# A change to a kernel

A Trainium2 kernel in raw Bass. Each change is traced through the code before it is run; then its result is given, and at the end why.

## The inputs

From the reference program:

~~~python
D_MODEL = 1024
BATCH = 1
SEQ = 512
DEPTH = 1
MEM_LEN = 256
RMS_EPS = 1e-6
SB_HEADS = 16
SB_HEAD_DIM = 64
SB_WIDTH = SB_HEADS * SB_HEAD_DIM
SB_BLOCK = 128
CONV_WIDTH = D_MODEL
CONV_K = 3
IN_COLS = 3 * SB_WIDTH + 3 * CONV_WIDTH + 2 * D_MODEL
IN_SPLITS = (SB_WIDTH, 2 * SB_WIDTH, 3 * SB_WIDTH,
             3 * SB_WIDTH + CONV_WIDTH, 3 * SB_WIDTH + 2 * CONV_WIDTH, 3 * SB_WIDTH + 3 * CONV_WIDTH,
             3 * SB_WIDTH + 3 * CONV_WIDTH + D_MODEL)
XATTN_HEADS = 4
XATTN_HEAD_DIM = D_MODEL // XATTN_HEADS
PEER_HEADS = 8
PEER_N_KEYS = 128
PEER_N_EXPERTS = PEER_N_KEYS * PEER_N_KEYS
PEER_KEY_DIM = 256
PEER_HALF = PEER_KEY_DIM // 2
PEER_TOPK = 16
PEER_TOKEN_CHUNK = 128
kernel_name = "hybrid_sb_shortconv_xmem_peer"
_drawn_inputs = setup_inputs
def setup_inputs(seed: int = 0) -> dict:
    key = jax.random.key(seed)
    ks = jax.random.split(key, 24)
    def w(k, shape, fan_in):
        return jax.random.normal(k, shape, jnp.float32) * (fan_in ** -0.5)
    def gain(k, shape):
        return 1.0 + 0.02 * jax.random.normal(k, shape, jnp.float32)
    L = DEPTH
    return {
        "x": jax.random.normal(ks[0], (BATCH, SEQ, D_MODEL), jnp.float32),
        "mem": jax.random.normal(ks[1], (BATCH, MEM_LEN, D_MODEL), jnp.float32),
        "norm_mix": gain(ks[2], (L, D_MODEL)),
        "w_in": w(ks[3], (L, D_MODEL, IN_COLS), D_MODEL),
        "conv_w": w(ks[4], (L, CONV_K, CONV_WIDTH), CONV_K),
        "w_branch_attn": w(ks[5], (L, SB_WIDTH, D_MODEL), SB_WIDTH),
        "w_branch_conv": w(ks[6], (L, CONV_WIDTH, D_MODEL), CONV_WIDTH),
        "w_out": w(ks[7], (L, D_MODEL, D_MODEL), D_MODEL),
        "norm_xattn": gain(ks[8], (L, D_MODEL)),
        "norm_mem": gain(ks[9], (L, D_MODEL)),
        "xattn_wq": w(ks[10], (L, D_MODEL, XATTN_HEADS * XATTN_HEAD_DIM), D_MODEL),
        "xattn_wk": w(ks[11], (L, D_MODEL, XATTN_HEADS * XATTN_HEAD_DIM), D_MODEL),
        "xattn_wv": w(ks[12], (L, D_MODEL, XATTN_HEADS * XATTN_HEAD_DIM), D_MODEL),
        "xattn_wo": w(ks[13], (L, XATTN_HEADS * XATTN_HEAD_DIM, D_MODEL), XATTN_HEADS * XATTN_HEAD_DIM),
        "norm_ffn": gain(ks[14], (L, D_MODEL)),
        "peer_w_query": w(ks[15], (L, D_MODEL, PEER_HEADS * PEER_KEY_DIM), D_MODEL),
        "peer_sub_keys": w(ks[16], (L, PEER_HEADS, 2, PEER_N_KEYS, PEER_HALF), PEER_HALF),
        "peer_u": w(ks[17], (L, PEER_N_EXPERTS, D_MODEL), D_MODEL),
        "peer_v": w(ks[18], (L, PEER_N_EXPERTS, D_MODEL), PEER_HEADS),
        "norm_final": gain(ks[19], (D_MODEL,)),
    }
def setup_inputs(seed=0):
    import zlib
    import numpy as np
    out = dict(_drawn_inputs(seed))
    spreads = {}
    factors = {'norm_xattn': 8.0, 'norm_mem': 6.338, 'norm_final': 8.047, 'norm_ffn': 8.0}
    for name, (base, spread) in spreads.items():
        noise = np.random.default_rng([zlib.crc32(name.encode()), seed]).standard_normal(out[name].shape)
        drawn = base * np.exp(spread * noise) if base else spread * noise
        out[name] = __import__('jax').numpy.asarray(drawn.astype(out[name].dtype))
    for name, factor in factors.items():
        out[name] = (out[name] * factor).astype(out[name].dtype)
    return out
~~~

## The kernel

This version passes the check below. Parts that the changes do not touch are left out, as marked.

~~~python
from contextlib import ExitStack
import concourse.bass as bass
from concourse import mybir
F32 = mybir.dt.float32
U32 = mybir.dt.uint32
F32R = mybir.dt.float32r
ALU = mybir.AluOpType
ACT = mybir.ActivationFunctionType
AX = mybir.AxisListType
P = 128
BANK = 512
EPS = 1e-6
GELU_C = 2.0 * 0.7978845608028654
GELU_FLOOR = -50.0
LOWEST = -3.0e38
KB = 1024
def build_trunk(nc, x, mem, norm_mix, w_in, conv_w, w_branch_attn, w_branch_conv, w_out,
                norm_xattn, norm_mem, xattn_wq, xattn_wk, xattn_wv, xattn_wo,
                norm_ffn, peer_w_query, peer_sub_keys, peer_u, peer_v, norm_final, out):
    D = x.shape[2]
    SEQ = x.shape[1]
    M = mem.shape[1]
    KT = D // P
    TT = SEQ // P
    SBH, DH = 16, 64
    XH, XD = 4, D // 4
    PH, NK, TOPK = peer_sub_keys.shape[1], peer_sub_keys.shape[3], 16
    CONVK = conv_w.shape[1]
    NROW = 3 * KT + CONVK * KT
    NQ = 2 * PH
    HT = 2
    HN = HT * P
    assert SBH * DH == D and (KT, TT, M // P, NK, TOPK, PH) == (8, 4, 2, 128, 16, 8)
    XSCALE = float(XD) ** -0.5
    def attention_units(h):
        units = [(kind, h, 0) for kind in ("z", "exln", "max", "hi", "lo")]
        for hd in range(SBH):
            more = hd + 1 < SBH
            if more:
                units.append(("z", h, hd + 1))
            if hd:
                units.append(("y", h, hd - 1))
            units.append(("c", h, hd))
            if more:
                units.append(("exln", h, hd + 1))
            units += [("cj", h, n) for n in range(3 * hd // 2, 3 * (hd + 1) // 2)]
            if more:
                units.append(("max", h, hd + 1))
            units.append(("wexp", h, hd))
            if more:
                units += [("hi", h, hd + 1), ("lo", h, hd + 1)]
            units += [("taken", h, n) for n in range(3 * hd // 2, 3 * (hd + 1) // 2)]
            if hd:
                units.append(("yout", h, hd - 1))
        return units + [("y", h, SBH - 1), ("yout", h, SBH - 1)]
    def front_units(h):
        units = [("param", h, 0)] if h == 0 else []
        units += [("n1", h, i) for i in range(HT)]
        units += [("q", h, p) for p in range(4)] + [("k", h, p) for p in range(4)]
        units += [("v", h, c) for c in range(2)]
        if h == 0:
            units += [("keys", h, n) for n in range(4)] + [("memn", h, i) for i in range(2)]
        units += attention_units(h)
        for p in range(4):
            units += [(kind, h, 2 * p + b) for kind in ("gc", "ga", "wc", "wa") for b in range(2)]
        units += [("wo", h, c) for c in range(2)]
        if h == 0:
            units += [("xk", h, p) for p in range(4)]
        units += [("n2", h, i) for i in range(HT)]
        units += [("xq", h, p) for p in range(4)]
        units += [("s", h, 0)]
        if h == 0:
            units += [("xv", h, 0)]
        units += [("s", h, 1)]
        if h == 0:
            units += [("xv", h, 1)]
        units += [("p", h, i) for i in range(HT)] + [("o", h, m) for m in range(KT)]
        units += [("xo", h, c) for c in range(2)] + [("n3", h, i) for i in range(HT)]
        units += [("pq", h, j) for j in range(PH + 1)]
        return units
    FRONT = [front_units(h) for h in range(2)]
    def jobs_of(kind, n):
        if kind == "pq":
            return 2 * (n < PH) + (n > 0)
        return {"param": 1, "n1": 2, "q": 2, "k": 2, "v": 2, "keys": 1, "memn": 2, "cj": 1, "gc": 1, "ga": 1, "wc": 1,
                "wa": 1, "wo": 2, "xk": 2, "n2": 2, "xq": 2, "s": 2, "xv": 2, "p": 2, "o": 1, "xo": 2,
                "n3": 2}.get(kind, 0)
    NJB, JB0 = 3, 5
    JOB = {}
    count = 0
    for unit in FRONT[0] + FRONT[1]:
        JOB[unit] = count
        count += jobs_of(unit[0], unit[2])
    NJOBS = count
    RS = 6
    COLQ, COLK, COLV, COLX, COLB, COLC, COLGA, COLGC = (KT * n for n in range(8))
    w_in2 = w_in[0]
    PAIRED = {"q": (w_in2, COLQ), "k": (w_in2, COLK), "xk": (xattn_wk[0], 0), "xq": (xattn_wq[0], 0),
              "pq": (peer_w_query[0], 0)}
    SINGLE = {"gc": (w_in2, COLGC), "ga": (w_in2, COLGA), "wc": (w_branch_conv[0], 0), "wa": (w_branch_attn[0], 0)}
    BY_TOKENS = {"v": (w_in2, COLV), "wo": (w_out[0], 0), "xv": (xattn_wv[0], 0), "xo": (xattn_wo[0], 0)}
    LOADS = []
    CHUNK = {}
    def feature_loads(w2, col, closes):
        for a in range(2):
            LOADS.append((w2.rearrange("(k p) n -> p k n", p=P)[:, 4 * a:4 * a + 4, P * col:P * col + 2 * P], closes))
    def token_loads(w2, col, closes):
        for a in range(4):
            LOADS.append((w2.rearrange("(k p) n -> p k n", p=P)[:, 2 * a:2 * a + 2, P * col:P * col + BANK], closes))
    for unit in FRONT[0] + FRONT[1]:
        kind, h, n = unit
        CHUNK[unit] = len(LOADS)
        if kind in PAIRED and not (kind == "pq" and n == PH):
            feature_loads(PAIRED[kind][0], PAIRED[kind][1] + 2 * n, JOB[unit] + 1)
        elif kind in SINGLE:
            if n % 2 == 0:
                feature_loads(SINGLE[kind][0], SINGLE[kind][1] + n, JOB[(kind, h, n + 1)])
            else:
                CHUNK[unit] = CHUNK[(kind, h, n - 1)]
        elif kind == "cj":
            if n % 2 == 0:
                feature_loads(w_in2, (COLX, COLC, COLB)[n % 6 // 2] + 2 * (n // 6), JOB[(kind, h, n + 1)])
            else:
                CHUNK[unit] = CHUNK[(kind, h, n - 1)]
        elif kind in BY_TOKENS:
            token_loads(BY_TOKENS[kind][0], BY_TOKENS[kind][1] + 4 * n, JOB[unit] + 1)
    STEPS = TT * PH * TOPK
    HSTEPS = STEPS // 2
    GROUPS = TT * PH
    HG = GROUPS // 2
    URING, VRING, DRING, GRING, IRING = 8, 6, 8, 4, 8
    CHUNKS, BLOCKS = 64, 128
    def spread(first, last, count):
        return [HSTEPS + first + n * (last - first) // count for n in range(count)]
    T_SLOT = HSTEPS + 8
    CH_SLOT = spread(12, 46, 32) + spread(142, 170, 32)
    BLK_SLOT = spread(48, 140, 64) + spread(171, 264, 64)
    V_SLOT = spread(24, 46, 22) + spread(48, 141, 14) + spread(142, 170, 88) + spread(171, 280, 132)
    V_AHEAD, DIAG_AHEAD = 4, 2
    END = V_SLOT[-1] + 1
    ADD_SLOT = HSTEPS + 141
    FIN_SLOT = {2: HSTEPS + 225}
    V_OF, DIAG_OF, PAIR_OF = {}, {}, {}
    for m, slot in enumerate(V_SLOT):
        V_OF.setdefault(slot + V_AHEAD, []).append(m)
        DIAG_OF.setdefault(slot - DIAG_AHEAD, []).append(m)
        if m % 2:
            PAIR_OF.setdefault(slot, []).append(m - 1)
    def group(g):
        return (g // 2, g % 2, 0) if g < HG else ((g - HG) % PH, (g - HG) // PH, 1)
    COST = {"n1": 1, "q": 7, "k": 7, "v": 7, "z": 1, "c": 2, "y": 2, "cj": 3.5, "gc": 3.5, "ga": 3.5, "wc": 3.5,
            "wa": 3.5, "wo": 7, "n2": 2, "xq": 7, "s": 3, "p": 2, "o": 1, "xo": 7, "n3": 2, "pq": 7.5}
    S_FIRST, S_LAST = 26, 253
    total = sum(COST.get(unit[0], 0) for unit in FRONT[1])
    SLOT = {}
    seen = 0
    for unit in FRONT[1]:
        SLOT[unit] = S_FIRST + int((S_LAST - S_FIRST) * seen / total)
        seen += COST.get(unit[0], 0)
    with ExitStack() as ctx:
        base = nc.sbuf_base
        base += -base % 32
        def at(name, shape, kb, dt=F32):
            return nc.alloc_sbuf_tensor_at(name, shape, dt, offset=base + int(kb * KB))
        def sem(name):
            return ctx.enter_context(nc.semaphore(name))
        hbuf = at("hbuf", [P, TT, D], 0)
        u_rows = at("u_rows", [P, URING, D], 16)
        mem_tok = at("mem_tok", [P, 2, D], 16)
        memT = at("memT", [P, KT, M], 24)
        keys_raw = at("keys_raw", [P, NQ, P], 32)
        mem_nb = at("mem_nb", [P, 2, D], 40)
        sc1 = at("sc1", [P, HT, PH, 2, NK], 48)
        rows = at("rows", [NROW, P], 48)
        xn1 = at("xn1", [P, HT, D], 64)
        v_rows = at("v_rows", [P, VRING, D], 48)
        kT = at("kT", [P, KT, SEQ], 72)
        sc2 = at("sc2", [P, HT, PH, 2, NK], 72)
        vbuf = at("vbuf", [P, TT, D], 88)
        xn2 = at("xn2", [P, HT, D], 88)
        g_ffn = at("g_ffn", [P, D], 96)
        hot_a = at("hot_a", [P, 16, P], 96)
        g_fin = at("g_fin", [P, D], 96)
        spb = at("spb", [P, 896], 104)
        sp_hi = at("sp_hi", [P, 896], 107.5, F32R)
        sp_lo = at("sp_lo", [P, 896], 111, F32R)
        wbuf = at("wbuf", [P, 896], 114.5)
        cxs = at("cxs", [P, 2, HN], 118)
        ytap = at("ytap", [P, 2, HN], 120)
        merged = at("merged", [P, KT, HN], 104)
        sgc = at("sgc", [P, 4, HN], 112)
        sga = at("sga", [P, 4, HN], 116)
        xnb = at("xnb", [P, HT, D], 104)
        probs_tok = at("probs_tok", [P, HT, D], 108)
        q3 = at("q3", [P, 4, HN], 116)
        d_rows = at("d_rows", [P, 4, D], 104)
        e1T = at("e1T", [P, HT, P], 120)
        e2T = at("e2T", [P, HT, P], 121)
        yconv = at("yconv", [P, KT, HN], 122)
        probsT = at("probsT", [P, 2, XH, HN], 122)
        diag = at("diag", [P, DRING, P // 2], 122)
        ident64 = at("ident64", [P, P // 2], 125)
        hot_b = at("hot_b", [P, 2, 8, 64], 126)
        memk = at("memk", [P, KT, M], 130)
        memv = at("memv", [P, 2, D], 138)
        keysT = at("keysT", [P, NQ, NK], 146)
        wring = at("wring", [P, RS, KB], 154)
        xT = at("xT", [P, KT, HN], 178)
        qT = at("qT", [P, KT, HN], 186)
        gates = at("gates", [P, 64, HN], 130)
        small = [194.0]
        def tiny(name, shape, dt=F32):
            words = 1
            for s in shape[1:]:
                words *= s
            t = at(name, shape, small[0], dt)
            small[0] += (4 * words + -4 * words % 32) / KB
            return t
        ident = tiny("ident", [P, P])
        iota_a = at("iota_a", [P, P], small[0])
        iota_b = at("iota_b", [P, P], small[0] + 0.5)
        wT = at("wT", [P, HT, P], small[0] + 1)
        ident_r = tiny("ident_r", [P, P], F32R)
        ntri = tiny("ntri", [P, P], F32R)
        nones_r = tiny("nones_r", [P, P], F32R)
        nmask_r = tiny("nmask_r", [P, P], F32R)
        wgt = at("wgt", [P, HG, TOPK], small[0])
        u_pad = tiny("u_pad", [P, 2, HN + CONVK - 1])
        cols = tiny("cols", [P, NROW])
# ... lines 230 to 259 left out
        ps = ctx.enter_context(nc.psum_tensor("ps", [P, 8, BANK], F32))
# ... lines 261 to 320 left out
        def bank(job):
            return ps[:, JB0 + job % NJB, :]
        def wait_free(eng, job):
            if job >= NJB:
                eng.wait_ge(bank_free[job % NJB], job // NJB)
        def wait_job(eng, job):
            eng.wait_ge(bank_done[job % NJB], job // NJB + 1)
        def wait_taken(eng, job):
            eng.wait_ge(bank_free[job % NJB], job // NJB + 1)
        def done(job):
            return bank_done[job % NJB]
        def free(job):
            return bank_free[job % NJB]
        def wait_load(eng, n):
            eng.wait_ge(w_ready[n % RS], 16 * (n // RS + 1))
        def key_tiles(h):
            return 2 * h + 2
        def width(h, t):
            return HN if t <= 2 * h else P
        def span(h):
            return 256 * (2 * h + 1) + P
        def zbuf(h, hd):
            b = 2 * (hd % 2)
            if h == 0:
                return ps[:, b, 0:span(0)]
            return ps[:, b:b + 2, :].rearrange("p a n -> p (a n)")[:, 0:span(1)]
        def zcols(hd, t, lo, n):
            o = 256 * t + lo
            return ps[:, 2 * (hd % 2) + o // BANK, o % BANK:o % BANK + n]
        NORM = {}
        for h in range(2):
            for i in range(HT):
                for n, kind in enumerate(("n1", "n2", "n3", "fin")):
                    NORM[(kind, h, i)] = None
        order_of_norms = [u for u in FRONT[0] + FRONT[1] if u[0] in ("n1", "n2", "n3", "memn")]
        order_of_norms += [("fin", 1, 0), ("fin", 0, 0), ("fin", 0, 1), ("fin", 1, 1)]
        for n, u in enumerate(order_of_norms):
            NORM[u] = n
        XN = {u: n for n, u in enumerate([u for u in order_of_norms if u[0] in ("n1", "n2", "memn")])}
        SIG = {u: n for n, u in enumerate([u for u in FRONT[0] + FRONT[1] if u[0] in ("gc", "ga")])}
        def head(h, hd):
            return SBH * h + hd
        def experts_of(g):
            return idx2[:, g - HG, :] if g >= HG else idx[:, g % IRING, :]
        @block.sync
        def _(sp):
            def load(n):
                src, _ = LOADS[n]
                if n >= RS:
                    wait_job(sp, LOADS[n - RS][1])
                k, cols_n = src.shape[1], src.shape[2]
                sp.dma_start(wring[:, n % RS, :].rearrange("p (k n) -> p k n", k=k), src).then_inc(w_ready[n % RS], 16)
            for i in range(HT):
                sp.dma_start(hbuf[:, i, :], x[0, P * i:P * (i + 1), :]).then_inc(x_in[i], 16)
            for n in range(RS):
                load(n)
            sp.dma_start(g_ffn[:, :], norm_ffn[0].partition_broadcast(P)).then_inc(gffn_in, 16)
            sp.dma_start(mem_tok[:, :, :], mem[0].rearrange("(i p) d -> p i d", p=P)).then_inc(mem_in, 16)
            for i in range(HT, TT):
                sp.dma_start(hbuf[:, i, :], x[0, P * i:P * (i + 1), :]).then_inc(x_in[i], 16)
            again = CHUNK[("xq", 1, 0)]
            for n in range(RS, len(LOADS)):
# ... lines 383 to 396 left out
            for n, t in enumerate((2, 0, 1, 3)):
                sp.wait_ge(fin_done, n + 1)
                sp.dma_start(out[0, P * t:P * (t + 1), :], hbuf[:, t, :]).then_inc(out_done, 16)
            sp.wait_ge(out_done, 16 * TT)
        @block.gpsimd
# ... lines 402 to 450 left out
        def _(pe):
            pe.wait_ge(consts, 10)
            def transposes(job, tiles):
                wait_free(pe, job)
                for n, t in enumerate(tiles):
                    mm = pe.transpose(bank(job)[:, P * n:P * (n + 1)], t, ident[:, :])
                mm.then_inc(done(job), 1)
            def normed_transposes(unit, source):
                for half in range(2):
                    transposes(JOB[unit] + half, [source[:, P * k:P * (k + 1)] for k in range(4 * half, 4 * half + 4)])
            def feature_job(job, chunk, b, act):
                wait_free(pe, job)
                for k in range(KT):
                    if k % 4 == 0 and b == 0:
                        wait_load(pe, chunk + k // 4)
                    w = wring[:, (chunk + k // 4) % RS, :].rearrange("p (k n) -> p k n", k=4)
                    mm = pe.matmul(bank(job)[:, 0:HN], w[:, k % 4, P * b:P * (b + 1)], act[:, k, :],
                                   start=(k == 0), stop=(k == KT - 1))
                mm.then_inc(done(job), 1)
            def token_jobs(job, chunk, act):
                for i in range(HT):
                    wait_free(pe, job + i)
                for k in range(KT):
                    if k % 2 == 0:
                        wait_load(pe, chunk + k // 2)
                    w = wring[:, (chunk + k // 2) % RS, :].rearrange("p (k n) -> p k n", k=2)
                    for i in range(HT):
                        mm = pe.matmul(bank(job + i), act[:, k, P * i:P * (i + 1)], w[:, k % 2, :],
                                       start=(k == 0), stop=(k == KT - 1))
                        if k == KT - 1:
                            mm.then_inc(done(job + i), 1)
            def scores_of_head(h, hd):
                m, r = hd // 2, DH * (hd % 2)
                if head(h, hd) >= 2:
                    pe.wait_ge(wt_done, head(h, hd) - 1)
                for t in range(key_tiles(h)):
                    n = width(h, t)
                    pe.matmul(zcols(hd, t, 0, n), kT[r:r + DH, m, P * t:P * (t + 1)], qT[r:r + DH, m, HN - n:HN],
                              start=(t % 2 == 0), stop=False, skip_group_check=True)
                for t in range(2 * h, 2 * h + 2):
                    mm = pe.matmul(zcols(hd, t, 0, P), ident_r[:, :], nmask_r[:, :], start=False, stop=False,
                                   skip_group_check=True)
                mm.then_inc(z_done, 1)
            def subtract_sums(h, hd):
                pe.wait_ge(lo_done, head(h, hd) + 1)
                last = key_tiles(h) - 1
                for t in range(last + 1):
                    for tt in range(t, last + 1):
                        n = width(h, tt)
                        for part in (sp_hi, sp_lo):
                            mm = pe.matmul(zcols(hd, t, width(h, t) - n, n), (ntri if tt == t else nones_r)[:, :],
                                           part[:, 256 * tt:256 * tt + n], start=False,
                                           stop=(tt == last and part is sp_lo), skip_group_check=True)
                mm.then_inc(c_done, 1)
            def weighted_values(h, hd):
                r = DH * (hd % 2)
                pe.wait_ge(wt_done, head(h, hd) + 1)
                if head(h, hd) >= 2:
                    pe.wait_ge(y_out, head(h, hd) - 1)
                for t in range(key_tiles(h)):
                    n = width(h, t)
                    mm = pe.matmul(ps[r:r + DH, ypart, HN - n:HN], vbuf[:, t, DH * hd:DH * (hd + 1)],
                                   wbuf[:, 256 * t:256 * t + n], start=(t == 0), stop=(t == key_tiles(h) - 1))
                mm.then_inc(y_done, 1)
            def cross_scores(job, i):
                for half in range(2):
                    wait_free(pe, job + half)
                    for hh in range(2):
                        for k in range(2):
                            kt = 2 * (2 * half + hh) + k
                            mm = pe.matmul(bank(job + half)[:, M * hh:M * (hh + 1)], qT[:, kt, P * i:P * (i + 1)],
                                           memk[:, kt, :], start=(k == 0), stop=(k == 1))
                    mm.then_inc(done(job + half), 1)
            def key_scores(job, j):
                wait_free(pe, job)
                for c in range(2):
                    wait_taken(pe, JOB[("pq", *half_of[job], j)] + (c if j == 0 else c))
                    for i in range(HT):
                        mm = pe.matmul(bank(job)[:, P * (2 * i + c):P * (2 * i + c + 1)],
                                       q3[:, 2 * (j % 2) + c, P * i:P * (i + 1)], keysT[:, 2 * j + c, :],
                                       start=True, stop=True)
                mm.then_inc(done(job), 1)
            half_of = {}
            def front(unit):
                kind, h, n = unit
                job, chunk = JOB[unit], CHUNK[unit]
                if kind == "param":
                    pe.wait_ge(par_in, 64)
                    pe.transpose(bank(job)[:, 0:NROW], rows[:, :], ident[0:NROW, 0:NROW]).then_inc(done(job), 1)
                elif kind in ("n1", "n2"):
                    pe.wait_ge(xn_done, XN[unit] + 1)
                    normed_transposes(unit, xnb[:, n, :])
                elif kind == "memn":
                    pe.wait_ge(xn_done, XN[unit] + 1)
# ... lines 545 to 548 left out
                elif kind == "keys":
                    pe.wait_ge(keys_in, 16)
                    transposes(job, [keys_raw[:, 4 * n + c, :] for c in range(4)])
                elif kind in ("q", "k", "xq", "xk"):
                    if n == 0 and kind != "k":
                        last = {"q": ("n1", h, 1), "xq": ("n2", h, 1), "xk": ("memn", h, 1)}[kind]
                        for b in range(2):
                            wait_taken(pe, JOB[last] + b)
                            wait_taken(pe, JOB[(last[0], h, 0)] + b)
                    for b in range(2):
                        feature_job(job + b, chunk, b, memT if kind == "xk" else xT)
                elif kind in ("cj", "gc", "ga"):
                    feature_job(job, chunk, n % 2, xT)
# ... lines 562 to 570 left out
                    if kind == "xo" and n == 0:
                        for m in range(KT - NJB, KT):
                            wait_taken(pe, JOB[("o", h, m)])
                    token_jobs(job, chunk, {"v": xT, "xv": memT, "wo": merged, "xo": qT}[kind])
                elif kind == "z":
                    if n == 0:
                        for b in range(2):
                            for p in range(2, 4):
                                wait_taken(pe, JOB[("q", h, p)] + b)
                                wait_taken(pe, JOB[("k", h, p)] + b)
                            wait_taken(pe, JOB[("v", h, b)])
                            wait_taken(pe, JOB[("v", h, b)] + 1)
                    scores_of_head(h, n)
                elif kind == "c":
                    subtract_sums(h, n)
                elif kind == "y":
                    weighted_values(h, n)
                elif kind == "s":
                    if n == 0:
                        for p in range(2, 4):
                            for b in range(2):
                                wait_taken(pe, JOB[("xq", h, p)] + b)
                    cross_scores(job, n)
                elif kind == "p":
                    pe.wait_ge(xp_done, 2 * (HT * h + n + 1))
                    for mb in range(2):
                        transposes(job + mb, [probs_tok[:, n, M * hx + P * mb:M * hx + P * (mb + 1)] for hx in range(XH)])
                elif kind == "o":
                    if n == 0:
                        for i in range(2):
                            for mb in range(2):
                                wait_taken(pe, JOB[("p", h, i)] + mb)
                    wait_free(pe, job)
                    for mb in range(2):
                        mm = pe.matmul(bank(job)[:, 0:HN], memv[:, mb, P * n:P * (n + 1)], probsT[:, mb, n // 2, :],
                                       start=(mb == 0), stop=(mb == 1))
                    mm.then_inc(done(job), 1)
                elif kind == "pq":
                    if n == 0:
                        for i in range(HT):
                            for b in range(2):
                                wait_taken(pe, JOB[("n3", h, i)] + b)
                    if n < PH:
                        for b in range(2):
                            feature_job(job + b, chunk, b, xT)
                    if n:
                        half_of[job + 2 * (n < PH)] = (h,)
                        key_scores(job + 2 * (n < PH), n - 1)
            def expert_pair(m):
                if m == 0:
                    pe.wait_ge(wt_done, 2 * SBH)
                if m == HSTEPS // 2:
                    pe.wait_ge(hadd, 2)
                pe.wait_ge(diag_rdy, m + 2)
                for k in (m, m + 1):
                    pe.wait_ge(v_ready[k % VRING], 16 * (k // VRING + 1))
                first, last = m % (HSTEPS // 2) == 0, m % (HSTEPS // 2) == HSTEPS // 2 - 2
                for c in range(2):
                    for k, turn in ((m, 0), (m + 1, 64)):
                        for r in (0, 64):
                            o = (r + turn) % P
                            mm = pe.matmul(ps[o:o + 64, 2 * (r // 64) + c, :], diag[r:r + 64, k % DRING, :],
                                           v_rows[r:r + 64, k % VRING, BANK * c:BANK * (c + 1)],
                                           start=first, stop=last)
                mm.then_inc(v_used, 1)
            def table_transposes():
                pe.wait_ge(wgt_rdy, HG)
                for b in range(NJB):
                    wait_taken(pe, NJOBS - 1 - b)
                for i in range(HT):
                    for c in range(2):
                        pe.transpose(ps[:, 6, P * (2 * i + c):P * (2 * i + c + 1)], e12[:, i, c, :], ident[:, :])
                for i in range(HT):
                    mm = pe.transpose(ps[:, 7, P * i:P * (i + 1)], wst[:, i, :], ident[:, :])
                mm.then_inc(t_done, 1)
            def gate_chunk(ch):
                pe.wait_ge(hot_rdy, ch + 1)
                if ch < 4:
                    pe.wait_ge(t_out, 3)
                else:
                    pe.wait_ge(wb_out, ch - 3)
                if ch == 0:
                    pe.wait_ge(y_out, 2 * SBH)
                if ch == CHUNKS // 2:
                    pe.wait_ge(hdense, HT)
                for t in range(8):
                    mm = pe.matmul(ps[:, 4 + ch % 4, 64 * t:64 * (t + 1)], hot_a[:, 8 * (ch % 2) + t, :],
                                   hot_b[:, ch % 2, t, :], start=True, stop=True)
                mm.then_inc(wb_done, 1)
            def dense_block(j):
                if j % 64 == 0:
                    pe.wait_ge(wb_out, CHUNKS // 2 * (j // 64 + 1))
                pe.wait_ge(d_ready[j % 4], 16 * (j // 4 + 1))
                for i in range(HT):
                    for c in range(2):
                        mm = pe.matmul(ps[:, 4 + 2 * i + c, :], gates[:, j % 64, P * i:P * (i + 1)],
                                       d_rows[:, j % 4, BANK * c:BANK * (c + 1)],
                                       start=(j % 64 == 0), stop=(j % 64 == 63))
                mm.then_inc(d_used, 1)
            for unit in FRONT[0]:
                front(unit)
            for unit in FRONT[1]:
                front(unit)
            for tau in range(HSTEPS, END):
                if tau == T_SLOT:
                    table_transposes()
                for m in PAIR_OF.get(tau, []):
                    expert_pair(m)
                for ch in range(CHUNKS):
                    if CH_SLOT[ch] == tau:
                        gate_chunk(ch)
                for j in range(BLOCKS):
                    if BLK_SLOT[j] == tau:
                        dense_block(j)
        @block.scalar
        def _(act):
            act.preload_act_table_set("natural_log_exp_and_others")
            for n, src in enumerate((norm_mix, norm_xattn, norm_mem)):
                act.dma_start(rows[KT * n:KT * (n + 1), :], src[0].rearrange("(k p) -> k p", p=P)).then_inc(par_in, 16)
            act.dma_start(rows[3 * KT:NROW, :], conv_w[0].rearrange("c (k p) -> (c k) p", p=P)).then_inc(par_in, 16)
            act.dma_start(keys_raw[:, :, :], peer_sub_keys[0].rearrange("h c n d -> n (h c) d")).then_inc(keys_in, 16)
            def inverse_rms(unit, src, sink):
                n = NORM[unit]
                act.activation(sink, src, ACT.Square, scale=float(D) ** -0.5,
                               accum_out=ms[:, n:n + 1]).then_inc(sq_done, 1)
                act.wait_ge(sq_done, n + 1)
                act.activation(rms[:, n:n + 1], ms[:, n:n + 1], ACT.Ln, bias=eps_c[:, :]).then_inc(lr_done, 1)
                act.wait_ge(lr_done, n + 1)
                act.activation(rms[:, n:n + 1], rms[:, n:n + 1], ACT.Exp, scale=-0.5).then_inc(rms_done, 1)
            def normed(unit, src, to):
                n = NORM[unit]
                act.wait_ge(rms_done, n + 1)
                act.activation(to, src, ACT.Copy, scale=rms[:, n:n + 1]).then_inc(xn_done, 1)
            def take(job, to, n=HN, scale=1.0):
                wait_job(act, job)
                act.activation(to, bank(job)[:, 0:n], ACT.Copy, scale=scale).then_inc(free(job), 1)
            def sigmoid(unit, to, last_reader, count):
                job, n = JOB[unit], SIG[unit]
                if count:
                    act.wait_ge(last_reader, count)
                wait_job(act, job)
                act.activation(to, bank(job)[:, 0:HN], ACT.Exp, scale=-1.0).then_inc(free(job), 1)
                wait_taken(act, job)
                act.activation(to, to, ACT.Ln, bias=1.0).then_inc(sg_step, 1)
                act.wait_ge(sg_step, n + 1)
                act.activation(to, to, ACT.Exp, scale=-1.0).then_inc(sg_done, 1)
            def front(unit):
                kind, h, n = unit
                job = JOB[unit]
                tile = HT * h + n
                if kind == "n1":
                    act.wait_ge(x_in[tile], 16)
                    if unit == ("n1", 0, 0):
                        act.wait_ge(consts, 4)
                    if h:
                        wait_job(act, JOB[("pq", 0, PH)])
                    inverse_rms(unit, hbuf[:, tile, :], xnb[:, n, :])
                    normed(unit, hbuf[:, tile, :], xnb[:, n, :])
                elif kind == "n2":
                    for c in range(2):
                        wait_taken(act, JOB[("wo", h, c)] + n)
                    inverse_rms(unit, hbuf[:, tile, :], xnb[:, n, :])
                    normed(unit, hbuf[:, tile, :], xnb[:, n, :])
                elif kind == "n3":
                    for c in range(2):
                        wait_taken(act, JOB[("xo", h, c)] + n)
                    inverse_rms(unit, hbuf[:, tile, :], xnb[:, n, :])
                elif kind == "memn":
                    act.wait_ge(mem_in, 16)
                    inverse_rms(unit, mem_tok[:, n, :], mem_nb[:, n, :])
                    normed(unit, mem_tok[:, n, :], mem_nb[:, n, :])
                elif kind == "q":
                    for b in range(2):
                        take(job + b, qT[:, 2 * n + b, :], scale=float(DH) ** -0.5)
                elif kind == "xq":
                    for b in range(2):
                        take(job + b, qT[:, 2 * n + b, :])
                elif kind == "k":
                    for b in range(2):
                        take(job + b, kT[:, 2 * n + b, HN * h:HN * (h + 1)])
                elif kind == "xk":
                    for b in range(2):
                        take(job + b, memk[:, 2 * n + b, :])
                elif kind == "v":
                    if n == 0 and h:
                        act.wait_ge(x3_done, HT)
                    for i in range(HT):
                        take(job + i, vbuf[:, HT * h + i, BANK * n:BANK * (n + 1)], n=BANK)
                elif kind == "xv":
                    for i in range(2):
                        take(job + i, memv[:, i, BANK * n:BANK * (n + 1)], n=BANK)
                elif kind == "exln":
                    a = spb[:, 0:span(h)]
                    act.wait_ge(z_done, head(h, n) + 1)
                    if head(h, n):
                        act.wait_ge(lo_done, head(h, n))
                    act.activation(a, zbuf(h, n), ACT.Abs).then_inc(zc_done, 1)
                    act.wait_ge(zc_done, head(h, n) + 1)
                    act.activation(a, a, ACT.Exp, scale=-1.0).then_inc(ez_done, 1)
                    act.wait_ge(ez_done, head(h, n) + 1)
                    act.activation(a, a, ACT.Ln, bias=1.0).then_inc(lnz_done, 1)
                elif kind == "hi":
                    act.wait_ge(sp_done, head(h, n) + 1)
                    if head(h, n):
                        act.wait_ge(c_done, head(h, n))
                    act.activation(sp_hi[:, 0:span(h)], spb[:, 0:span(h)], ACT.Copy).then_inc(hi_done, 1)
                elif kind == "wexp":
                    act.wait_ge(c_done, head(h, n) + 1)
                    if head(h, n):
                        act.wait_ge(y_done, head(h, n))
                    act.activation(wbuf[:, 0:span(h)], zbuf(h, n), ACT.Exp).then_inc(wt_done, 1)
                elif kind == "yout":
                    r = DH * (n % 2)
                    act.wait_ge(y_done, head(h, n) + 1)
                    act.activation(qT[r:r + DH, n // 2, :], ps[r:r + DH, ypart, 0:HN], ACT.Copy).then_inc(y_out, 1)
                elif kind == "taken":
                    m = 2 * (n // 6) + n % 2
                    if n % 6 // 2 == 0:
                        if n >= 6:
                            wait_taken(act, JOB[("cj", h, n - 4)])
                        take(JOB[("cj", h, n)], cxs[:, m % 2, :])
                elif kind == "gc":
                    if n == 0:
                        act.wait_ge(y_done, SBH * (h + 1))
                    sigmoid(unit, sgc[:, n % 4, :], mg_half, 8 * h + n - 3 if n >= 4 else 0)
                elif kind == "ga":
                    sigmoid(unit, sga[:, n % 4, :], mg_done, 8 * h + n - 3 if n >= 4 else 0)
                elif kind == "s":
                    act.wait_ge(xm_done, 2 * (tile + 1))
                    for hx in range(XH):
                        j = job + hx // 2
                        ex = act.activation(probs_tok[:, n, M * hx:M * (hx + 1)],
                                            bank(j)[:, M * (hx % 2):M * (hx % 2 + 1)], ACT.Exp, scale=XSCALE,
                                            bias=xneg[:, tile, hx:hx + 1], accum_out=xsum[:, tile, hx:hx + 1])
                        if hx % 2:
                            ex.then_inc(free(j), 1)
                elif kind == "p":
                    for mb in range(2):
                        wait_job(act, job + mb)
                        act.activation(probsT[:, mb, :, P * n:P * (n + 1)],
                                       bank(job + mb).rearrange("p (h t) -> p h t", h=XH),
                                       ACT.Copy).then_inc(free(job + mb), 1)
                elif kind == "o":
                    take(job, qT[:, n, :])
                elif kind == "pq":
                    if n < PH:
                        for b in range(2):
                            take(job + b, q3[:, 2 * (n % 2) + b, :])
                    if n:
                        j = job + 2 * (n < PH)
                        wait_job(act, j)
                        act.activation((sc2 if h else sc1)[:, :, n - 1, :, :],
                                       bank(j).rearrange("p (i c n) -> p i c n", i=HT, c=2),
                                       ACT.Copy).then_inc(free(j), 1)
            def gate_exp(g):
                act.wait_ge(best_rdy, g + 1)
                act.activation(gate_e[:, g % GRING, :], best[:, g % GRING, :], ACT.Exp,
                               bias=neg_best[:, g % GRING:g % GRING + 1],
                               accum_out=gate_s[:, g % GRING:g % GRING + 1]).then_inc(gate_rdy, 1)
            def gelu_exp(g):
                act.wait_ge(gl_done, 7 * g + 4)
                act.activation(gl[:, 2, :], gl[:, 1, :], ACT.Exp, scale=-GELU_C).then_inc(gle_done, 1)
            def diagonal(m):
                g, e = m // TOPK, m % TOPK
                if e == 0:
                    act.wait_ge(wgt_rdy, HG + g + 1)
                if m == 0:
                    act.wait_ge(iotas, 3)
                if m >= DRING:
                    act.wait_ge(v_used, (m - DRING) // 2 + 1)
                act.activation(diag[:, m % DRING, :], ident64[:, :], ACT.Copy,
                               scale=wgt[:, g, e:e + 1]).then_inc(diag_rdy, 1)
            def take_tables():
                act.wait_ge(t_done, 1)
                for c, to in enumerate((e1T, e2T)):
                    act.activation(to[:, :, :], ps[:, 6, :].rearrange("p (i c t) -> p i c t", i=HT, c=2)[:, :, c, :],
                                   ACT.Copy).then_inc(t_out, 1)
                act.activation(wT[:, :, :], ps[:, 7, 0:HN].rearrange("p (i t) -> p i t", i=HT),
                               ACT.Copy).then_inc(t_out, 1)
            def take_gates(ch):
                act.wait_ge(wb_done, ch + 1)
                if ch == CHUNKS // 2:
                    act.wait_ge(d_used, 64)
                t = 8 * (ch % 32)
                act.activation(gates[:, :, t:t + 8].rearrange("p b t -> p t b"),
                               ps[:, 4 + ch % 4, :].rearrange("p (t b) -> p t b", t=8), ACT.Copy).then_inc(wb_out, 1)
            def finish_norm(t):
                h, i = t // HT, t % HT
                if h == 0:
                    act.wait_ge(hdense, HT + i + 1)
                else:
                    act.wait_ge(hadd, 2 * (i + 1))
                inverse_rms(("fin", h, i), hbuf[:, t, :], xn2[:, 0, :])
            for unit in FRONT[0]:
                front(unit)
            gate_exp(0)
            gate_exp(1)
            rest = list(FRONT[1])
            for tau in range(END):
                while rest and SLOT[rest[0]] <= tau:
                    front(rest.pop(0))
                g, e = tau // TOPK, tau % TOPK
                if e == 5 and 0 < g <= GROUPS:
                    gelu_exp(g - 1)
                if e == 13 and g + 2 < GROUPS:
                    gate_exp(g + 2)
                if tau == T_SLOT + 1:
                    take_tables()
                for m in DIAG_OF.get(tau, []):
                    diagonal(m)
                for ch in range(CHUNKS):
                    if CH_SLOT[ch] + 1 == tau:
                        take_gates(ch)
# ... lines 884 to 888 left out
        def _(dve):
            dve.memset(u_pad[:, :, :], 0.0).then_inc(pads, 1)
            dve.wait_ge(pads, 1)
            def take_normed(job, i, to, g0):
                for half in range(2):
                    j = job + half
                    wait_job(dve, j)
                    src = bank(j).rearrange("p (k t) -> p k t", k=4)
                    dst = to[:, 4 * half:4 * half + 4, P * i:P * (i + 1)]
                    if g0 is None:
                        dve.tensor_copy(dst, src).then_inc(free(j), 1)
                    else:
                        gain = cols[:, g0 + 4 * half:g0 + 4 * half + 4].unsqueeze(2).to_broadcast([P, 4, P])
                        dve.tensor_tensor(dst, src, gain, ALU.mult).then_inc(free(j), 1)
# ... lines 903 to 925 left out
            def front(unit):
                kind, h, n = unit
                job = JOB[unit]
                tile = HT * h + n
                if kind == "param":
                    wait_job(dve, job)
                    dve.tensor_copy(cols[:, :], bank(job)[:, 0:NROW]).then_inc(free(job), 1)
                    wait_taken(dve, job)
                elif kind == "n1":
                    if h and n == 0:
                        wait_job(dve, JOB[("pq", 0, PH - 1)] + 1)
                    take_normed(job, n, xT, 0)
                elif kind == "n2":
                    take_normed(job, n, xT, KT)
                elif kind == "memn":
# ... lines 941 to 979 left out
                elif kind in ("wo", "xo"):
                    for i in range(HT):
                        wait_job(dve, job + i)
                        hh = hbuf[:, HT * h + i, BANK * n:BANK * (n + 1)]
                        dve.tensor_tensor(hh, bank(job + i), hh, ALU.add).then_inc(free(job + i), 1)
                elif kind == "s":
                    for half in range(2):
                        wait_job(dve, job + half)
                        rd = dve.tensor_reduce(xmax[:, tile, 2 * half:2 * half + 2],
                                               bank(job + half).rearrange("p (h m) -> p h m", h=2), AX.X, ALU.max)
                    rd.then_inc(xm_done, 1)
                    dve.wait_ge(xm_done, 2 * tile + 1)
                    dve.tensor_scalar(xneg[:, tile, :], xmax[:, tile, :], -XSCALE, None, ALU.mult).then_inc(xm_done, 1)
                elif kind == "p":
                    sjob = JOB[("s", h, n)]
                    for half in range(2):
                        wait_taken(dve, sjob + half)
                    dve.reciprocal(xinv[:, tile, :], xsum[:, tile, :]).then_inc(xp_done, 1)
                    dve.wait_ge(xp_done, 2 * tile + 1)
                    pr = probs_tok[:, n, :].rearrange("p (h m) -> p h m", h=XH)
                    dve.tensor_tensor(pr, pr, xinv[:, tile, :].unsqueeze(2).to_broadcast([P, XH, M]),
                                      ALU.mult).then_inc(xp_done, 1)
                elif kind == "x3":
                    pass
            def norm_tile(h, i):
                n = NORM[("n3", h, i)]
                if i == 0:
                    dve.wait_ge(gffn_in, 16 * (h + 1))
                dve.wait_ge(rms_done, n + 1)
                dve.scalar_tensor_tensor(out=(xn2 if h else xn1)[:, i, :], in0=hbuf[:, HT * h + i, :],
                                         scalar=rms[:, n:n + 1], in1=g_ffn[:, :], op0=ALU.mult,
                                         op1=ALU.mult).then_inc(x3_done, 1)
            tk_n = [0]
            def after(ins):
                ins.then_inc(tk, 1)
                tk_n[0] += 1
                return tk_n[0]
            def select(g):
                hd, i, h = group(g)
                r = g % GRING
                src = (sc2 if h else sc1)[:, i, hd, :, :]
                wait_taken(dve, JOB[("pq", h, hd + 1)] + 2 * (hd + 1 < PH))
                t = [0, 0]
                for b in (0, 8):
# ... lines 1024 to 1094 left out
            def dot(n):
                g, e = n // TOPK, n % TOPK
                hd, i, h = group(g)
                dve.wait_ge(u_ready[n % URING], 16 * (n // URING + 1))
                u = u_rows[:, n % URING, :]
                dve.tensor_tensor_reduce(out=u, in0=u, in1=(xn2 if h else xn1)[:, i, :], scale=1.0, scalar=0.0,
                                         op0=ALU.mult, op1=ALU.add,
                                         accum_out=dots[:, g % GRING, e:e + 1]).then_inc(u_used, 1)
# ... lines 1103 to 1162 left out
            def add_experts(i):
                dve.wait_ge(v_used, HSTEPS // 4 * (i + 1))
                hh = hbuf[:, HT + i, :]
                for r in range(2):
                    if r:
                        dve.wait_ge(hadd, 2 * i + 1)
                    dve.tensor_tensor(hh, ps[:, 2 * r:2 * r + 2, :].rearrange("p c n -> p (c n)"), hh,
                                      ALU.add).then_inc(hadd, 1)
            def add_dense(part):
                dve.wait_ge(d_used, BLOCKS // 2 * (part + 1))
                for i in range(HT):
                    hh = hbuf[:, i, :]
                    dve.tensor_tensor(hh, ps[:, 4 + 2 * i:6 + 2 * i, :].rearrange("p c n -> p (c n)"), hh,
                                      ALU.add).then_inc(hdense, 1)
            def finish(t):
                n = NORM[("fin", t // HT, t % HT)]
                dve.wait_ge(gfin_in, 16)
                dve.wait_ge(rms_done, n + 1)
                dve.scalar_tensor_tensor(out=hbuf[:, t, :], in0=hbuf[:, t, :], scalar=rms[:, n:n + 1], in1=g_fin[:, :],
                                         op0=ALU.mult, op1=ALU.mult).then_inc(fin_done, 1)
            def dense_layers(unit):
                if unit[0] == "n3":
                    if unit[2] == 0:
                        for i in range(HT):
                            norm_tile(unit[1], i)
                front(unit)
# ... lines 1189 to 1221 left out
_INS = ["x", "mem", "norm_mix", "w_in", "conv_w", "w_branch_attn", "w_branch_conv", "w_out", "norm_xattn", "norm_mem",
        "xattn_wq", "xattn_wk", "xattn_wv", "xattn_wo", "norm_ffn", "peer_w_query", "peer_sub_keys", "peer_u",
        "peer_v", "norm_final"]
def kernel(**inputs):
# ... lines 1226 to 1231 left out
    for name in _INS:
        a = _np.ascontiguousarray(inputs[name])
        arrays[f"in_{name}_dram"] = a
        args.append(nc.dram_tensor(f"in_{name}_dram", a.shape, _mybir.dt.from_np(a.dtype), kind="ExternalInput").ap())
    shape = inputs["x"].shape
    args.append(nc.dram_tensor("out_0_dram", shape, _mybir.dt.float32, kind="ExternalOutput").ap())
# ... lines 1238 to 1241 left out
~~~

## The check

Each version is built for the chip and then run in the instruction-level simulator with its race detector on. The run must end, and the outputs must be finite and agree with the reference within bounds. A version can fail by a data race, a semaphore race, a deadlock, NaN or inf, wrong values, a read of memory that it has not written, or a refusal by the build. The simulator fills memory that was never written with NaN and refuses most reads of bytes that still belong to an earlier tile.

## Change 1, to the kernel above

~~~diff
--- before.py
+++ after.py
@@ -38,8 +38,6 @@
             more = hd + 1 < SBH
             if more:
                 units.append(("z", h, hd + 1))
-            if hd:
-                units.append(("y", h, hd - 1))
             units.append(("c", h, hd))
             if more:
                 units.append(("exln", h, hd + 1))
@@ -47,6 +45,8 @@
             if more:
                 units.append(("max", h, hd + 1))
             units.append(("wexp", h, hd))
+            if hd:
+                units.append(("y", h, hd - 1))
             if more:
                 units += [("hi", h, hd + 1), ("lo", h, hd + 1)]
             units += [("taken", h, n) for n in range(3 * hd // 2, 3 * (hd + 1) // 2)]
@@ -55,6 +55,8 @@
         return units + [("y", h, SBH - 1), ("yout", h, SBH - 1)]
     def front_units(h):
         units = [("param", h, 0)] if h == 0 else []
+        if h == 0:
+            units += [("n1a", h, i) for i in range(HT)]
         units += [("n1", h, i) for i in range(HT)]
         units += [("q", h, p) for p in range(4)] + [("k", h, p) for p in range(4)]
         units += [("v", h, c) for c in range(2)]
@@ -65,9 +67,14 @@
             units += [(kind, h, 2 * p + b) for kind in ("gc", "ga", "wc", "wa") for b in range(2)]
         units += [("wo", h, c) for c in range(2)]
         if h == 0:
-            units += [("xk", h, p) for p in range(4)]
+            units += [("xk", h, 0)]
+        units += [("n2a", h, i) for i in range(HT)]
+        if h == 0:
+            units += [("xk", h, p) for p in range(1, 2)]
         units += [("n2", h, i) for i in range(HT)]
         units += [("xq", h, p) for p in range(4)]
+        if h == 0:
+            units += [("xk", h, 2), ("xk", h, 3)]
         units += [("s", h, 0)]
         if h == 0:
             units += [("xv", h, 0)]
@@ -76,7 +83,10 @@
             units += [("xv", h, 1)]
         units += [("p", h, i) for i in range(HT)] + [("o", h, m) for m in range(KT)]
         units += [("xo", h, c) for c in range(2)] + [("n3", h, i) for i in range(HT)]
-        units += [("pq", h, j) for j in range(PH + 1)]
+        units += [("pq", h, j) for j in range(PH - 2)]
+        if h == 0:
+            units += [("n1a", 1, i) for i in range(HT)]
+        units += [("pq", h, j) for j in range(PH - 2, PH + 1)]
         return units
     FRONT = [front_units(h) for h in range(2)]
     def jobs_of(kind, n):
@@ -718,19 +728,17 @@
                 kind, h, n = unit
                 job = JOB[unit]
                 tile = HT * h + n
-                if kind == "n1":
+                if kind == "n1a":
                     act.wait_ge(x_in[tile], 16)
-                    if unit == ("n1", 0, 0):
+                    if unit == ("n1a", 0, 0):
                         act.wait_ge(consts, 4)
-                    if h:
-                        wait_job(act, JOB[("pq", 0, PH)])
-                    inverse_rms(unit, hbuf[:, tile, :], xnb[:, n, :])
-                    normed(unit, hbuf[:, tile, :], xnb[:, n, :])
-                elif kind == "n2":
+                    inverse_rms(("n1", h, n), hbuf[:, tile, :], xnb[:, n, :])
+                    normed(("n1", h, n), hbuf[:, tile, :], xnb[:, n, :])
+                elif kind == "n2a":
                     for c in range(2):
                         wait_taken(act, JOB[("wo", h, c)] + n)
-                    inverse_rms(unit, hbuf[:, tile, :], xnb[:, n, :])
-                    normed(unit, hbuf[:, tile, :], xnb[:, n, :])
+                    inverse_rms(("n2", h, n), hbuf[:, tile, :], xnb[:, n, :])
+                    normed(("n2", h, n), hbuf[:, tile, :], xnb[:, n, :])
                 elif kind == "n3":
                     for c in range(2):
                         wait_taken(act, JOB[("xo", h, c)] + n)
~~~

### Trace

1. Hunks in order.
- Hunks 1 and 2: `("y", h, hd - 1)` moves from before `c(hd)` to after `wexp(hd)`. Touches PE order, `wbuf`, bank `ypart`, `wt_done`, `y_done`, `y_out`.
- Hunk 3: new units `n1a(0, i)` ahead of `n1(0, i)`.
- Hunk 4: the order becomes `xk0, n2a0, n2a1, xk1, n2, xq0..3, xk2, xk3, s0, xv0, s1`. Touches job numbers, `LOADS`, `memk`, `memT`, `xnb`.
- Hunk 5: `n1a(1, i)` sits between `pq(0,5)` and `pq(0,6)`.
- Hunk 6: ACT runs the `n1`/`n2` norms under `n1a`/`n2a`; the wait on job `pq(0,8)` goes.

2. New kinds. `JOB[unit]` and `CHUNK[unit]` are filled for every unit, and `jobs_of` gives 0 for an unknown kind. The printed PE branches match neither `n1a` nor `n2a`. `COST.get` gives 0, so `n2a(1,i)` gets a slot no later than `n2(1,0)`. Part of DVE `front` is left out; its printed branches do not match the new names either.

3. Norm counts. `inverse_rms` waits `sq_done >= n + 1` with n from `NORM`. Index order: n1(0) 0,1; memn 2,3; n2(0) 4,5; n3(0) 6,7; n1(1) 8,9. ACT executes n1a(0), memn, n2a(0), n3(0), n1a(1): the same sequence. `XN`: n1(0) 0,1; memn 2,3; n2(0) 4,5; n1(1) 6,7; n2(1) 8,9. PE's `xn_done >= XN + 1` therefore still names the right write. Counts agree.

4. Does moving y make a cycle? ACT `wexp(hd)` waits `y_done >= head`, that is y(hd-1), which PE reaches after c(hd) and the cj jobs.
- hd=1: PE runs z2, c1, cj1, cj2, y0. y0 needs `wt_done >= 1`, from wexp(0). The cj jobs precede the y that ACT awaits, so they must not need `taken(1)`. cj1 and cj2 need the jobs three before them, which belong to units before cj0.
- hd=2: cj3 needs cj0, taken at hd=0. hd=3: cj4, cj5 need cj1, cj2, taken at hd=1.
- hd=15: cj22, cj23 need cj19, cj20, from hd=13.

The needed takes are two heads back, so no cycle appears in printed lines; the DVE side of `taken` is left out.

5. `wbuf` and `ypart`. wexp(hd) overwrites `wbuf` only after `act.wait_ge(y_done, head(h, n))`. y(hd-1) waits `y_out >= head(h,hd-1) - 1`, covering the previous use of its 64 partitions; the other half is in different quadrants, which the Trainium skill's PSUM page keeps apart for collisions and for clearing of written bits. `yout(hd-1)` follows y(hd-1) on both lists. At the end, y14 follows wexp15 and y15 follows that; wexp(1,0) waits 16. Closed.

6. Early n1a(1). It writes `xnb`, 104 to 112 KiB, after n3(0). `q3` starts at 116, so the running pq work is apart from it. `probs_tok` at 108 was last read by the `p` transposes; n3 wrote the same bytes after `wait_taken` on the xo jobs, which follow `p` on PE. The n2 transposes are also earlier on PE. `hbuf` tiles 2 and 3 are covered by `act.wait_ge(x_in[tile], 16)`. The removed wait protected none of these bytes. DVE's overwrite of `xT` keeps its wait on `pq(0,7)+1`.

7. n2a(0) over `merged`, 104 to 112. n=0 writes 104 to 108, k-tiles 0 to 3. It waits for the first job of both wo units, whose last matmul is at k=7, after both token tiles have used k=0..3. n=1 waits for the second jobs. Closed by `wait_taken(act, JOB[("wo", h, c)] + n)`.

8. Weight loads follow the new list; each waits for `LOADS[n - RS][1]`, the closing job of the slot's earlier chunk, and PE consumes in list order. `memT` is still last read by xv1, as before. The gpsimd loads over it are in left-out lines.

9. Who orders `memk` before `s(0,0)`? Let xq0 b=0 be job q. xq uses q..q+7, xk2 q+8 and q+9, xk3 q+10 and q+11, s0 q+12 and q+13. ACT writes `memk[:, 2 * n + b, :]`: q+8 gives tile 4, q+9 tile 5, q+10 tile 6, q+11 tile 7. PE's `s` branch waits only for `JOB[("xq", h, p)] + b`, p=2,3: jobs q+4..q+7. Formerly all xk takes preceded the xq takes on ACT's FIFO, so those waits covered `memk`. Now xk2 and xk3 are taken after them.

10. Do the bank waits in `cross_scores` close it? half=0: `wait_free` of q+12 requires q+9 freed; it reads tiles 0..3, safe. half=1: `wait_free` of q+13 requires q+10 freed; it reads kt = 4..7. Tiles 4, 5 and 6 are covered by ACT's in-order completion up to q+10. Tile 7 comes from q+11, whose free increment goes to the bank of q+14. The first PE wait for that is in xv0, `wait_free(pe, job + 0)`, after s0 has issued. `mm.then_inc(done(q+11))` orders ACT after PE's projection, not PE's later read after ACT's write.

11. Could another wait order them? The s branch and `cross_scores` are fully printed and hold no other. PE reads `memk[:, 7, :]` (hh=1, k=1) with nothing ordering it after `take(q+11)`. The overview page of the Trainium skill says engines run independently and synchronise only through semaphores. If the read came early the tile would be unwritten, but the missing edge exists on every schedule.

12. For s(0,1), PE has passed xv0's wait on q+11; for h=1 there are no xk units. The fault is limited to s(0,0), half 1, tile 7. The y move, norm split and early n1a hold in the printed lines. Forecast: the race detector reports PE's read of `memk` tile 7 against ACT's write. A read of the unwritten tile is only the timing-dependent consequence and ranks below it.

Verdict before the run: it fails with a data race (chance of passing: 4 in 100).

### Result

The version failed with a data race.

~~~text
RaceCondition: Single-core race (core 0)
WRITE(memk_86) without proper synchronization with prior op READ(memk_86) which is PE instruction #1033, but this WRITE is only synchronized with PE instructions through #1025.
Prior Instruction I-5396 :  PE Matmult out=[dt.float32@ps_set+2816:[[4096, 128], [1, 256]]] in=[dt.float32@memk_86_set+1792:[[2048, 128], [1, 256]], dt.float32@qT_91_set+1792:[[2048, 128], [1, 128]]] start_tensor_calc=False stop_tensor_calc=True tile_size=(128, 128) tile_position=(0, 0)  update:S[bank_done0]++1
Current Instruction I-10849 : ACT Activation wait:S[bank_done1]>=38 out=[dt.float32@memk_86_set+1792:[[2048, 128], [1, 256]]] in=[dt.float32@ps_set+3072:[[4096, 128], [1, 256]], 0, 1, 0] func=ActivationFunctionType.Copy  update:S[bank_free1]++1
~~~

## Trying a fix

Steps 9 to 11 found it. `memk_86_set+1792` is tile 7, written after `bank_done1 >= 38`, job 112 of `xk3`; `bank_done0` marks job 114, half 1 of `s(0,0)`. The `s` branch must wait for both `xk3` takes.

~~~diff
--- before.py
+++ after.py
@@ -601,4 +601,7 @@
                             for b in range(2):
                                 wait_taken(pe, JOB[("xq", h, p)] + b)
+                        if h == 0:
+                            for b in range(2):
+                                wait_taken(pe, JOB[("xk", h, 3)] + b)
                     cross_scores(job, n)
                 elif kind == "p":
~~~

The wait for `bank_free1 >= 38` puts PE's first score after ACT's write of tile 7, and ACT's order covers tiles 0 to 6. ACT reaches both takes without any score, so no cycle arises. The next increment of that bank follows job 115, which PE issues after the wait, so the count is safe. The remaining risk is a second fault in left-out DVE or gpsimd lines, touched by the moved `y` or `n1a` units. Chance of passing: 88 in 100.

The patched version passed the check.

The run confirms that ordering `s(0,0)` after the `xk3` takes clears the check; the patched version was not run on a chip. The patch cures the fault and keeps the whole change. The cause's "must wait for both `xk3` takes" is too strong: `wait_free` of q+13 already covers q+10. Half 0 loses its possible overlap with the last takes; the q+11 wait just before half 1 would also do.

## Why change 1 failed

The deciding rule, from the overview page of the Trainium skill, is that engines synchronise only through semaphores. In the original kernel every xk take preceded the xq takes on ACT's queue, which the PSUM page calls strict FIFO, so PE's waits for the xq takes covered all of `memk`. A chip could read an old or unwritten tile 7. The message names PE's read as the prior operation and ACT's write as the current one, so the simulator took the read first.

The trace in hindsight. The cause is right: steps 9 to 11 decided it by listing the jobs q+8 to q+13 and showing that `wait_free` of q+13 stops at q+10. Steps 2, 4 and 8 leaned partly on left-out DVE and gpsimd lines. The patched version keeps the moved y, `n1a`, `n2a`, the late xk2 and xk3 and the dropped `pq` wait, so its pass settles those doubts for the simulator only, and for all hunks together.

To carry over. When units are reordered, list which buffers a later reader got ordered only through a FIFO engine's earlier takes, and recount the job numbers that its remaining bank waits really cover, down to the last tile.
